# A change to a kernel

A Trainium2 kernel in Tile. Each change is traced through the code before it is run; then its result is given, and at the end why.

## The inputs

From the reference program:

~~~python
D_MODEL = 1024
BATCH = 1
SEQ = 512
DEPTH = 2
GROUP_W = D_MODEL // 2
HEAD_DIM = 64
N_HEADS = GROUP_W // HEAD_DIM
D_MIX = 3 * GROUP_W
NORM_EPS = 1e-6
DECAY_LORA = 64
ICL_LORA = 64
RWKV_IN = 3 * GROUP_W + DECAY_LORA + ICL_LORA
GN_EPS = 64e-5
CONV_W = 4
LRU_C = 8.0
Q_LORA = D_MODEL // 4
KV_LORA = D_MODEL // 8
QK_NOPE = 64
QK_ROPE = 32
V_DIM = HEAD_DIM
ROPE_BASE = 10000.0
Q_BLOCK = 128
SPLITS = (RWKV_IN, GROUP_W, GROUP_W, GROUP_W, Q_LORA, KV_LORA, QK_ROPE, GROUP_W)
D_IN = RWKV_IN + GROUP_W + GROUP_W + GROUP_W + Q_LORA + KV_LORA + QK_ROPE + GROUP_W
kernel_name = "hybrid_rwkv7_rglru_mla_heads"
~~~

The reference program's inputs, by name, type and shape:

~~~text
x: float32 [1, 512, 1024]
ln_g: float32 [2, 1024]
w_in: float32 [2, 1024, 4128]
rwkv_mu: float32 [2, 1664]
rwkv_w0: float32 [2, 512]
rwkv_w2: float32 [2, 64, 512]
rwkv_a0: float32 [2, 512]
rwkv_a2: float32 [2, 64, 512]
rwkv_k_k: float32 [2, 512]
rwkv_k_a: float32 [2, 512]
rwkv_r_k: float32 [2, 8, 64]
rwkv_lnx_g: float32 [2, 512]
rwkv_lnx_b: float32 [2, 512]
lru_conv_w: float32 [2, 4, 512]
lru_conv_b: float32 [2, 512]
lru_ga_w: float32 [2, 8, 64, 64]
lru_ga_b: float32 [2, 512]
lru_gx_w: float32 [2, 8, 64, 64]
lru_gx_b: float32 [2, 512]
lru_lam: float32 [2, 512]
lru_out_g: float32 [2, 512]
mla_q_norm_g: float32 [2, 256]
mla_w_uq: float32 [2, 256, 768]
mla_kv_norm_g: float32 [2, 128]
mla_w_ukv: float32 [2, 128, 1024]
mla_out_g: float32 [2, 512]
w_out: float32 [2, 1536, 1024]
final_g: float32 [1024]
~~~

## The kernel

This version passes the check below. Parts that the changes do not touch are left out, as marked.

~~~python
from contextlib import ExitStack
import concourse.bass as bass
import concourse.tile as tile
from concourse import mybir
from concourse._compat import with_exitstack
F32 = mybir.dt.float32
F32R = mybir.dt.float32r
BF16 = mybir.dt.bfloat16
I32 = mybir.dt.int32
AF = mybir.ActivationFunctionType
ALU = mybir.AluOpType
AX = mybir.AxisListType
PSUM = bass.MemoryType.PSUM
T = 512
D = 1024
DEPTH = 2
NH = 8
EPS = 1e-6
GN_EPS = 64e-5
LAT = 416
NEG = -1e30
EH = 0.6065306597126334
_VEC = [
    ("mu", 13), ("w0", 4), ("a0", 4), ("k_k", 4), ("k_a", 4), ("r_k", 4), ("lnx_g", 4), ("lnx_b", 4),
    ("cw", 16), ("cb", 4), ("ga_b", 4), ("gx_b", 4), ("lam", 4), ("out_g", 4), ("mla_g", 4), ("qn_g", 2), ("kvn_g", 1), ("ln_g", 8),
]
VO = {}
_o = 0
for _n, _c in _VEC:
    VO[_n] = _o
    _o += _c
NV = _o
_CST = [("ident", 128), ("amask", 128), ("cen", 128)]
CO = {}
_o = 0
for _n, _c in _CST:
    CO[_n] = (_o, _o + _c)
    _o += _c
NCST = _o
@with_exitstack
def body(ctx, tc, x, wc, wl, wo, w2a2, gagx, wuq, wukv, vec, ln_g, fin_g, cst, out, depth=DEPTH):
    nc = tc.nc
    V, A, G = nc.vector, nc.scalar, nc.gpsimd
    P1 = ctx.enter_context(tc.tile_pool(name="p1", bufs=1))
    SB = ctx.enter_context(tc.tile_pool(name="sb", bufs=1))
    PS = ctx.enter_context(tc.tile_pool(name="ps", bufs=1, space=PSUM))
    DR = ctx.enter_context(tc.tile_pool(name="dr", bufs=1, space=bass.MemoryType.DRAM))
    cnt = [0]
    QS, QH = "sssssussussu", "sssus,ssssu,uuu,u sssus,ssssu,uuu,u sssus,ssssu,uuu,u u,uuu,uu,uuuuuuuu"
    BN = (2, 2, 0, 0)
    ORD1 = "M0 L0 L1 C0 M1 C1 P0 L2 O0 M2 U1 O1 C2 U2 P1 L3 M3 C3 U0 P2 O2"
    ORD2 = "G0 U3 G1 P3 G2 Z0 Z1 O3 G3 X0 f4 Z2 f0 f1 J0 f2 J1 K0 f3 V0 K1 V1 f5 V2 V3"
    ORD3 = "B0 H0 H1 H2 H3 A3 H4 H5 H6 H7 N0 A2 B1 g0 g1 R0 t0 t6 t1 t2 t4 Y0 t5 t3 t7 T0 g2 g3 T1"
    LO = "0ig12uw3yvcm"
    Q1 = "aoooottttaaaooookvvqvkqvkqkqqqqq"
    WA, WB, WC, WD = 4, 2, 2, 5
    def tl(tag, shape, dt=F32, bufs=1):
        cnt[0] += 1
        return SB.tile(list(shape), dt, tag=tag, name=f"{tag}_{cnt[0]}", bufs=bufs)
    def g2(shape=(128, 512)):
        return tl("g2", shape, F32, bufs=11)
    def c2(shape=(128, 512), dt=F32):
        return tl("c2", shape, dt, bufs=7)
    def c4(shape, dt=F32):
        return tl("c4", shape, dt, bufs=10)
    def c8(shape):
        return tl("c8", shape, F32, bufs=1)
    def am(shape):
        return tl("am", shape, F32, bufs=2)
    def sm(shape):
        return tl("sm", shape, F32, bufs=24)
    def ps(shape=(128, 512)):
        cnt[0] += 1
        return PS.tile(list(shape), F32, tag="ps", name=f"ps_{cnt[0]}", bufs=2)
    def ck(shape=(128, 512)):
        cnt[0] += 1
        return PS.tile(list(shape), F32, tag="ck", name=f"ck_{cnt[0]}", bufs=2)
    def acc(shape=(128, 512)):
        cnt[0] += 1
        return PS.tile(list(shape), F32, tag="acc", name=f"acc_{cnt[0]}", bufs=4)
    def spill():
        cnt[0] += 1
        return DR.tile([128, 512], F32, name=f"dr_{cnt[0]}")
    last = [None]
    cur = [None]
    SETS = {"S": "sigmoid_and_others", "E": "natural_log_exp_and_others", "Q": "sqrt_and_others"}
    NOSYNC = mybir.DependencyInfo(mybir.DependencyClass.NoSync, mybir.DependencyReason.DATA)
    def chained(ins):
        ins = getattr(ins, "ins", ins)
        if last[0] is not None:
            tc.add_manual_dep(ins, last[0].name, NOSYNC, reason="table order")
        last[0] = ins
    PE = nc.tensor
    def act(out, in_, func, **kw):
        st = {AF.Sigmoid: "S", AF.Tanh: "S", AF.Sqrt: "Q"}.get(func, "E")
        if cur[0] != st:
            chained(A.preload_act_table_set(SETS[st]))
            cur[0] = st
        chained(A.activation(out=out, in_=in_, func=func, **kw))
    def copy(out, in_, **kw):
        i = A.activation(out=out, in_=in_, func=AF.Copy, **kw)
        return getattr(i, "ins", i)
    C = P1.tile([128, NCST], F32, name="C")
    xv = x.rearrange("(n p) d -> p n d", p=128)
    hsrc = {(tt, n): xv[:, tt, n * 512:(n + 1) * 512] for tt in range(4) for n in range(2)}
    h, hss, hg, xn = {}, {}, {}, {}
    def norm_gains(g):
        gb = c4([128, D])
        nc.sync.dma_start(out=gb, in_=g.partition_broadcast(128))
        return gb
    def x_load(tt):
        h[tt] = c4([128, D])
        for n in range(2):
            nc.sync.dma_start(out=h[tt][:, n * 512:(n + 1) * 512], in_=hsrc[tt, n])
    vecs = P1.tile([128, DEPTH, NV], F32, name="vecs")
    cmk = g2([128, 2, 128])
    raws, gb0 = {}, c4([128, D])
    def raw_weights(j, hf):
        raws[j, hf] = tl("wr", [128, 512], F32, bufs=3)
        nc.sync.dma_start(out=raws[j, hf], in_=wc[0, j, :, 4 * hf:4 * hf + 4, :].rearrange("p k c -> p (k c)"))
    loads = {
        "i": lambda: nc.sync.dma_start(out=C[:, 0:128], in_=cst[:, 0:128]),
        "v": lambda: nc.sync.dma_start(out=vecs, in_=vec),
        "c": lambda: nc.sync.dma_start(out=C[:, 128:NCST], in_=cst[:, 128:NCST]),
        "g": lambda: nc.sync.dma_start(out=gb0, in_=ln_g[0].partition_broadcast(128)),
        "m": lambda: nc.sync.dma_start(out=cmk, in_=cst[:, NCST + 1280:NCST + 1536].rearrange("p (a b) -> p a b", a=2)),
        "u": lambda: raw_weights(12, 0),
        "w": lambda: raw_weights(12, 1),
        "y": lambda: raw_weights(0, 0),
    }
    for t in LO:
        x_load(int(t)) if t.isdigit() else loads[t]()
    def cc(n):
        return C[:, CO[n][0]:CO[n][1]]
    ident, amask, cen = cc("ident"), cc("amask"), cc("cen")
    bones = P1.tile([128, 128], F32R, name="bones")
    cmask = P1.tile([128, 128], F32, name="cmask")
    ones2 = P1.tile([128, 2], F32, name="ones2")
    G.memset(ones2, 1.0)
    smask = P1.tile([128, 8, 64], F32, name="smask")
    G.memset(smask, 1.0)
    G.memset(smask[:, :, 0:1], 0.0)
    omu = P1.tile([128, DEPTH, 13], F32, name="omu")
    def rsqrt(ms, shape, tag=None):
        y, t = [tl(tag, shape, bufs=2) if tag else sm(shape) for _ in range(2)]
        V.tensor_scalar(out=y.bitcast(I32), in0=ms.bitcast(I32), scalar1=1, scalar2=None, op0=ALU.logical_shift_right)
        V.tensor_scalar(out=y.bitcast(I32), in0=y.bitcast(I32), scalar1=-1.0, scalar2=float(0x5F3759DF), op0=ALU.mult, op1=ALU.add)
        for _ in range(3):
            V.tensor_tensor(out=t, in0=y, in1=y, op=ALU.mult)
            V.scalar_tensor_tensor(out=t, in0=t, scalar=-0.5, in1=ms, op0=ALU.mult, op1=ALU.mult)
            V.scalar_tensor_tensor(out=y, in0=t, scalar=1.5, in1=y, op0=ALU.add, op1=ALU.mult)
        return y
    def f(ap):
        return ap.bitcast(F32)
    def split(src, H, L, eng_l=None):
        copy(H, src)
        return (eng_l or V).tensor_tensor(out=L, in0=src, in1=f(H), op=ALU.subtract)
    behind, hc = [], {}
    wn = [0]
    wmod = [4]
    def weights(src, n=512, raw=None):
        if raw is None:
            raw = tl("wr", [128, n], F32, bufs=3)
            nc.sync.dma_start(out=raw, in_=src)
        H = tl("wH", [128, n], F32R, bufs=4)
        L = tl("wL", [128, n], F32R, bufs=4)
        wn[0] += 1
        i = copy(H, raw)
        if behind:
            tc.add_manual_dep(i, behind.pop(0).name, NOSYNC, reason="issue order")
        (V if wn[0] % wmod[0] == 0 else G).tensor_tensor(out=L, in0=raw, in1=f(H), op=ALU.subtract)
        return H, L
    def mm3(o, a, b, start, stop):
        PE.matmul(o, a[0], b[0], start=start, stop=False)
        PE.matmul(o, a[0], b[1], start=False, stop=False)
        PE.matmul(o, a[1], b[0], start=False, stop=stop)
    def h_half(tt, n):
        if n == 0:
            hss[tt] = sm([128, 2])
        junk = g2()
        A.activation(out=junk, in_=h[tt][:, n * 512:(n + 1) * 512], func=AF.Square, scale=1.0 / 32.0, accum_out=hss[tt][:, n:n + 1])
    def h_rstd(tt):
        ms = sm([128, 1])
        V.scalar_tensor_tensor(out=ms, in0=hss[tt][:, 0:1], scalar=EPS, in1=hss[tt][:, 1:2], op0=ALU.add, op1=ALU.add)
        return rsqrt_ln(ms, [128, 1])
    def rsqrt_ln(ms, shape):
        y, t = sm(shape), sm(shape)
        act(y, ms, AF.Ln)
        act(y, y, AF.Exp, scale=-0.5)
        V.tensor_tensor(out=t, in0=y, in1=y, op=ALU.mult)
        V.scalar_tensor_tensor(out=t, in0=t, scalar=-0.5, in1=ms, op0=ALU.mult, op1=ALU.mult)
        V.scalar_tensor_tensor(out=y, in0=t, scalar=1.5, in1=y, op0=ALU.add, op1=ALU.mult)
        return y
    sp8 = P1.tile([128, DEPTH, 4], F32, name="sp8")
    nsp8 = P1.tile([128, DEPTH, 4], F32, name="nsp8")
# ... lines 196 to 198 left out
        V.scalar_tensor_tensor(out=l0, in0=lam, scalar=-1.0, in1=lam, op0=ALU.mult, op1=ALU.min)
        act(l1, l0, AF.Exp)
        V.tensor_scalar(out=l2, in0=l1, scalar1=2.0, scalar2=None, op0=ALU.add)
        V.reciprocal(out=l3, in_=l2)
        V.tensor_tensor(out=l1, in0=l1, in1=l3, op=ALU.mult)
        V.tensor_tensor(out=l2, in0=l1, in1=l1, op=ALU.mult)
        V.tensor_scalar(out=l3, in0=l2, scalar1=1.0 / 17.0, scalar2=1.0 / 15.0, op0=ALU.mult, op1=ALU.add)
# ... lines 206 to 208 left out
        V.tensor_tensor(out=l3, in0=l3, in1=l1, op=ALU.mult)
        V.tensor_scalar(out=l0, in0=lam, scalar1=-1.0, scalar2=0.0, op0=ALU.mult, op1=ALU.max)
        V.scalar_tensor_tensor(out=l0, in0=l3, scalar=2.0, in1=l0, op0=ALU.mult, op1=ALU.add)
        V.tensor_scalar(out=sp8, in0=l0, scalar1=8.0, scalar2=None, op0=ALU.mult)
        V.tensor_scalar(out=nsp8, in0=l0, scalar1=-8.0, scalar2=None, op0=ALU.mult)
    def norm_start(l, gb):
        xn[l] = (tl("xH", [128, 8, T], F32R), tl("xL", [128, 8, T], F32R), gb)
    def norm_gain(l, tt, n):
        hg[tt, n] = g2()
        (G, V)[n].tensor_tensor(out=hg[tt, n], in0=h[tt][:, n * 512:(n + 1) * 512], in1=xn[l][2][:, n * 512:(n + 1) * 512], op=ALU.mult)
    def norm_tile(l, tt):
# ... lines 220 to 222 left out
        for j in range(2):
# ... lines 224 to 231 left out
            for k in range(4):
                PE.transpose(p[:, k, :], src[:, k * 128:(k + 1) * 128], ident)
            xh = xH[:, 4 * j:4 * j + 4, c]
            hc[tt] = copy(xh, p)
            i = V.tensor_tensor(out=xL[:, 4 * j:4 * j + 4, c], in0=p, in1=f(xh), op=ALU.subtract)
        return i
    ov = out.rearrange("(n p) d -> p n d", p=128)
    def final_tile(tt):
        rs = h_rstd(tt)
        for n in range(2):
            y = hg[tt, n]
            if n:
                V.tensor_scalar(out=y, in0=y, scalar1=rs, scalar2=None, op0=ALU.mult)
            else:
                copy(y, y, scale=rs)
            (nc.sync, nc.scalar)[n].dma_start(out=ov[:, tt, n * 512:(n + 1) * 512], in_=y)
    def one_layer(l):
        def vc(n, j):
            o = VO[n] + j
            return vecs[:, l, o:o + 1]
        xH, xL, _ = xn[l]
        def xk(k):
            return xH[:, k, :], xL[:, k, :]
        def proj(j, halves=False):
            if halves:
                o = acc()
                W = [weights(wc[l, j, :, 4 * hf:4 * hf + 4, :].rearrange("p k c -> p (k c)"), raw=raws.pop((j, hf), None)) for hf in range(2)]
# ... lines 259 to 269 left out
        def proj_parts(j):
            o = acc()
            def part(hf):
                H, L = weights(wc[l, j, :, 4 * hf:4 * hf + 4, :].rearrange("p k c -> p (k c)"))
                for k in range(4):
                    s = slice(k * 128, (k + 1) * 128)
                    kk = 4 * hf + k
                    mm3(o, (H[:, s], L[:, s]), xk(kk), kk == 0, kk == 7)
            return o, [lambda: part(0), lambda: part(1)]
        def gate_raw(j, o=None):
            o = o or proj(j)
            z = g2()
            copy(z, o)
            return z
        def silu(z):
            s = g2()
            act(s, z, AF.Sigmoid)
            G.tensor_tensor(out=z, in0=z, in1=s, op=ALU.mult)
            return z
        def gate(j, o=None):
            return silu(gate_raw(j, o))
        def token_sums(sq):
            o = ck([128, 8])
            for tt in range(4):
                PE.matmul(o[:, 2 * tt:2 * tt + 2], sq[:, tt * 128:(tt + 1) * 128], ones2, start=True, stop=True)
            return o
        def mix_rstd(s, root=rsqrt):
            ms = sm([128, 8])
            V.tensor_scalar(out=ms, in0=s, scalar1=1.0 / 512.0, scalar2=EPS, op0=ALU.mult, op1=ALU.add)
            return root(ms, [128, 8])
        def ysplit(y, eng=None):
            t = c4([128, 2, T], F32R)
            split(y, t[:, 0, :], t[:, 1, :], eng or V)
            return t
        def out_steps(m, y):
            W, os = {}, {}
            def step(n, tt, k):
                if tt == 0 and k == 0:
                    W[n] = [weights(wo[l, m, n, :, i, :]) for i in range(4)]
                if k == 0:
                    os[n, tt] = tl("hp", [128, 512], bufs=3), acc()
                    nc.sync.dma_start(out=os[n, tt][0], in_=hsrc[tt, n])
                hp, o = os[n, tt]
# ... lines 313 to 320 left out
        def out_parts(m, y, rs):
            os = {}
            def part(n, k):
                if k == 0:
                    for tt in range(4):
                        os[tt] = tl("hp", [128, 512], bufs=3), acc()
                        nc.sync.dma_start(out=os[tt][0], in_=hsrc[tt, n])
                W = weights(wo[l, m, n, :, k, :])
# ... lines 329 to 338 left out
        def out_proj(m, y, rs, final):
# ... lines 340 to 344 left out
            for n in range(2):
                hps, os = {}, {}
                def start(tt):
                    hps[tt] = tl("hp", [128, 512], bufs=3)
                    nc.sync.dma_start(out=hps[tt], in_=hsrc[tt, n])
                    os[tt] = acc()
                def mm(tt, k, W):
                    c = slice(tt * 128, (tt + 1) * 128)
                    mm3(os[tt], (y[k][:, 0, c], y[k][:, 1, c]), W, k == 0, k == 3)
                def finish(tt):
                    o, hp = os[tt], hps[tt]
                    if final and n == 0:
                        h[tt] = c4([128, D])
                    hv = h[tt][:, n * 512:(n + 1) * 512] if final else hp
                    if rs is None:
# ... lines 360 to 371 left out
                if final and n == 1:
                    W = [weights(wo[l, m, n, :, k, :]) for k in range(4)]
# ... lines 374 to 378 left out
                else:
                    for tt in range(4):
                        start(tt)
                    for k in range(4):
                        W = weights(wo[l, m, n, :, k, :])
                        for tt in range(4):
                            mm(tt, k, W)
                        if k == 1 and callable(rs):
                            rs = rs()
                    for tt in range(4):
                        finish(tt)
        wmod[0] = WD
        def mixed(j, halves=False):
            o = proj(j, halves)
            pd = tl("hp", [128, T + 1], bufs=3)
            G.memset(pd[:, 0:1], 0.0)
            copy(pd[:, 1:T + 1], o, scale=vc("mu", j))
            m = g2()
            V.scalar_tensor_tensor(out=m, in0=o, scalar=omu[:, l, j:j + 1], in1=pd[:, 0:T], op0=ALU.mult, op1=ALU.add)
            return m
        w2, wa, wlo = c4([128, 2, T], F32R), c4([128, 2, T], F32R), c4([128, 2, T], F32R)
        lo, hi = slice(0, 64), slice(64, 128)
        for i, rr in enumerate((lo, hi)):
            wf = g2()
            nc.sync.dma_start(out=wf, in_=w2a2[l, i])
            copy(w2[:, i, :], wf)
            G.tensor_tensor(out=wlo[:, i, :], in0=wf, in1=f(w2[:, i, :]), op=ALU.subtract)
        m = mixed(12, True)
        act(m[lo], m[lo], AF.Tanh)
        for i, (rr, ro) in enumerate(((lo, hi), (hi, lo))):
            split(m[rr], wa[rr, i, :], wa[ro, i, :])
        AM = [am([128, 32, 128]) for _ in range(2)]
        UV = tl("UV", [128, 4, 8, 128])
        PC = tl("PC", [128, 4, 8], bufs=2)
        BT, AR, bonus = [], [], []
        def head_sums(s):
            H, L = c2(dt=F32R), c2(dt=F32R)
            split(s, H, L)
            o = ps()
            PE.matmul(o, bones, H, start=True, stop=False)
            PE.matmul(o, bones, L, start=False, stop=True)
            return o
        def ch8(ap):
            return ap.rearrange("p (c s) -> p c s", c=8)
        def ch42(ap, par):
            return ap.rearrange("p (c e s) -> p c e s", c=4, e=2)[:, :, par, :]
        sig, mix = {}, {}
        def low_rank(p):
            c = slice(p * 128, (p + 1) * 128)
            for i, (n, rr) in enumerate((("w0", lo), ("a0", hi))):
                o = ps()
                PE.matmul(o, w2[:, i, c], wa[:, i, :], start=True, stop=False)
                PE.matmul(o, wlo[:, i, c], wa[:, i, :], start=False, stop=True)
                s = g2()
                act(s, o, AF.Sigmoid, bias=vc(n, p))
                sig[n, p] = s
        def mixes(p):
            mix[p] = mixed(p, p == 0), mixed(4 + p), mixed(8 + p)
        def chain(p):
            r, k, v = mix[p]
            cl, a = sig["w0", p], sig["a0", p]
            V.tensor_tensor_scan(out=cl, data0=smask.rearrange("p c s -> p (c s)"), data1=cl, initial=0.0, op0=ALU.mult, op1=ALU.add)
            pw = g2([128, 8, 65])
            G.memset(pw[:, :, 0:1], 1.0)
            act(pw[:, :, 1:65], ch8(cl), AF.Exp, scale=-EH)
            Q = cl
            act(Q, cl, AF.Exp, scale=EH)
            sq = c2()
            A.activation(out=sq, in_=k, func=AF.Square, scale=vc("k_k", p))
            o = head_sums(sq)
            V.tensor_scalar(out=sq, in0=o, scalar1=1e-24, scalar2=None, op0=ALU.max)
            y, t = g2(), c2()
            act(y, sq, AF.Ln, scale=65536.0)
            act(y, y, AF.Exp, scale=-0.5)
            V.tensor_tensor(out=t, in0=y, in1=y, op=ALU.mult)
            V.scalar_tensor_tensor(out=t, in0=t, scalar=-32768.0, in1=sq, op0=ALU.mult, op1=ALU.mult)
            V.scalar_tensor_tensor(out=y, in0=t, scalar=1.5, in1=y, op0=ALU.add, op1=ALU.mult)
            kk = y
            V.scalar_tensor_tensor(out=kk, in0=k, scalar=vc("k_k", p), in1=y, op0=ALU.mult, op1=ALU.mult)
            ar = c4([128, 2, T])
            V.scalar_tensor_tensor(out=ch8(ar[:, 0, :]), in0=ch8(kk), scalar=-256.0, in1=pw[:, :, 0:64], op0=ALU.mult, op1=ALU.mult)
            b = kk
            V.scalar_tensor_tensor(out=b, in0=kk, scalar=256.0, in1=a, op0=ALU.mult, op1=ALU.mult)
            V.tensor_scalar(out=a, in0=a, scalar1=1.0, scalar2=vc("k_a", p), op0=ALU.subtract, op1=ALU.mult)
            V.scalar_tensor_tensor(out=k, in0=a, scalar=1.0, in1=k, op0=ALU.add, op1=ALU.mult)
            G.tensor_tensor(out=ch8(ar[:, 1, :]), in0=ch8(r), in1=pw[:, :, 1:65], op=ALU.mult)
            copy(PC[:, p, :], pw[:, :, 64])
            bk = c4([128, 8, 2, 64])
            for par in range(2):
                G.tensor_tensor(out=bk[:, par::2, par, :], in0=ch42(b, par), in1=ch42(Q, par), op=ALU.mult)
                G.tensor_tensor(out=bk[:, par::2, 1 - par, :], in0=ch42(k, par), in1=ch42(Q, par), op=ALU.mult)
            AR.append(ar)
            mix[p] += (bk,)
        def bonus_term(p):
            r, k, v, _ = mix[p]
            bo = r
            V.scalar_tensor_tensor(out=bo, in0=r, scalar=vc("r_k", p), in1=k, op0=ALU.mult, op1=ALU.mult)
            o = head_sums(bo)
            V.tensor_tensor(out=bo, in0=o, in1=v, op=ALU.mult)
            A.activation(out=bo, in_=bo, func=AF.Identity, bias=vc("lnx_b", p))
            bd = spill()
            nc.sync.dma_start(out=bd, in_=bo)
            bonus.append(bd)
        def products(p):
            ar, bk = AR[p], mix[p][3]
            for par in range(2):
                os = ps([128, 4, 128]), ck([128, 4, 128])
                for cp in range(4):
                    for e in range(2):
                        rr = slice(e * 64, (e + 1) * 64)
                        ch = 2 * cp + par
                        PE.matmul(os[e][:, cp, :].rearrange("p (x s) -> p x s", x=2), bk[rr, ch, :, :].rearrange("p x s -> p (x s)"),
                                  ar[rr, :, ch * 64:(ch + 1) * 64], start=True, stop=True)
                for e in range(2):
                    V.tensor_tensor(out=AM[par][:, p * 8 + e * 4:p * 8 + e * 4 + 4, :], in0=os[e],
                                    in1=amask.unsqueeze(1).to_broadcast([128, 4, 128]), op=ALU.mult)
            bt = c4([128, 8, 128])
            for j in range(2):
                o = ps()
                for i in range(4):
                    PE.transpose(o[:, i * 128:(i + 1) * 128], bk[:, 4 * j + i, :, :].rearrange("p x s -> p (x s)"), ident)
                copy(bt[:, 4 * j:4 * j + 4, :].rearrange("p a b -> p (a b)"), o)
            BT.append(bt)
        def values(p):
            v = mix[p][2]
            o = ps([128, 4, 128])
            for cp in range(4):
                PE.matmul(o[64:128, cp, :], v[:, (2 * cp) * 64:(2 * cp + 1) * 64], cen, start=True, stop=True)
                PE.matmul(o[0:64, cp, :], v[:, (2 * cp + 1) * 64:(2 * cp + 2) * 64], cen, start=True, stop=True)
            copy(UV[64:128, p, 0::2, :], o[64:128])
            copy(UV[0:64, p, 1::2, :], o[0:64])
        gza = []
        steps = {"L": low_rank, "M": mixes, "C": chain, "O": bonus_term, "P": products, "U": values}
        def run(order):
            for s in order.split():
                steps[s[0]](int(s[1]))
        run(ORD1)
        if l == 0:
            decay_rates()
        wmod[0] = WA
        gza = []
        def gate_a(p):
            z = gate(13 + p)
            zd = spill()
            nc.sync.dma_start(out=zd, in_=z)
            gza.append(zd)
        steps["G"] = gate_a
        gz = []
        steps["Z"] = lambda j: gz.append(gate(21 + j))
        yb = []
        stb = {}
        gw = tl("w2", [128, 2, 4, 64])
        nc.sync.dma_start(out=gw, in_=gagx[l])
        st = {}
        def lru_a(*js, o=None):
            for j in js:
                o = o or proj(17 + j)
                ub = g2([128, T + 3])
                G.memset(ub[:, 0:3], 0.0)
                copy(ub[:, 3:], o)
                xc = g2()
                A.activation(out=xc, in_=o, func=AF.Identity, scale=vc("cw", 12 + j), bias=vc("cb", j))
                for t in range(3):
                    V.scalar_tensor_tensor(out=xc, in0=ub[:, t:t + T], scalar=vc("cw", 4 * t + j), in1=xc, op0=ALU.mult, op1=ALU.add)
                gt = []
                for w in range(2):
                    o = ps()
                    for e in range(2):
                        hr = slice(64 * e, 64 * e + 64)
                        PE.matmul(o[hr, :], gw[hr, w, j, :], xc[hr, :], start=True, stop=True)
                    s = g2()
                    act(s, o, AF.Sigmoid, bias=vc("gx_b" if w else "ga_b", j))
                    gt.append(s)
                G.tensor_tensor(out=gt[1], in0=gt[1], in1=xc, op=ALU.mult)
                th = g2()
                act(th, gt[0], AF.Tanh, scale=sp8[:, l, j:j + 1])
                st[j] = (gt[0], gt[1], th)
                o = None
        def lru_b(*js):
            for j in js:
                a, bx, th = st[j]
                act(a, a, AF.Exp, scale=nsp8[:, l, j:j + 1])
                a2 = g2()
                G.tensor_tensor(out=a2, in0=a, in1=a, op=ALU.mult)
                V.scalar_tensor_tensor(out=a2, in0=a2, scalar=1.0, in1=th, op0=ALU.add, op1=ALU.mult)
                V.tensor_scalar(out=a2, in0=a2, scalar1=1.0e-34, scalar2=None, op0=ALU.max)
                st[j] += (a2,)
            for j in js:
                a, bx, th, a2 = st[j]
                act(a2, a2, AF.Sqrt)
                G.tensor_tensor(out=bx, in0=bx, in1=a2, op=ALU.mult)
                hs = th
                V.tensor_tensor_scan(out=hs, data0=a, data1=bx, initial=0.0, op0=ALU.mult, op1=ALU.add)
                sq = a2
                if j == 0:
                    stb[0] = tl("sqn", [128, T])
                    A.activation(out=stb[0], in_=hs, func=AF.Square)
                else:
                    A.activation(out=sq, in_=hs, func=AF.Square)
                    G.tensor_tensor(out=stb[0], in0=stb[0], in1=sq, op=ALU.add)
                V.scalar_tensor_tensor(out=hs, in0=hs, scalar=vc("out_g", j), in1=gz[j], op0=ALU.mult, op1=ALU.mult)
                yb.append(hs)
        inv = {}
        def substitute():
            X = c4([128, 32, 32])
            for q in range(4):
                par, blk = q // 2, q % 2
                rows = slice(32 * q, 32 * q + 32)
                V.transpose(out=X[rows].rearrange("p t s -> p (t s)"), in_=AM[par][rows, :, blk * 32:(blk + 1) * 32].rearrange("p s t -> p t s"))
            tm = tl("xt", [128, 240])
            for k in range(1, 31):
                n = 31 - k
                tv = tm[:, 0:n * k].rearrange("p (t s) -> p t s", t=n)
                V.tensor_tensor(out=tv, in0=X[:, k + 1:32, k:k + 1].to_broadcast([128, n, k]),
                                in1=X[:, k:k + 1, 0:k].to_broadcast([128, n, k]), op=ALU.mult)
                V.tensor_tensor(out=X[:, k + 1:32, 0:k], in0=X[:, k + 1:32, 0:k], in1=tv, op=ALU.add)
            V.memset(X.rearrange("p t s -> p (t s)")[:, 0:1024:33], 1.0)
            X1 = inv["X1"] = c4([128, 32, 32])
            V.transpose(out=X1.rearrange("p s y -> p (s y)"), in_=X.rearrange("p t s -> p s t"))
            TT = inv["T"] = c8([128, 32, 64])
            for q in range(4):
                par, blk = q // 2, q % 2
                rows = slice(32 * q, 32 * q + 32)
                if blk == 1:
                    G.memset(TT[rows, :, 0:32], 0.0)
                V.transpose(out=TT[rows, :, blk * 32:(blk + 1) * 32].rearrange("p s t -> p t s"), in_=X[rows].rearrange("p t s -> p (t s)"))
        def corner_left(hf):
            go = ck([128, 16, 32])
            for i in range(16):
                for par in range(2):
                    r0 = slice(64 * par, 64 * par + 32)
                    r1 = slice(64 * par + 32, 64 * par + 64)
                    sy = 16 * hf + i
                    PE.matmul(go[r1, i, :], AM[par][r0, sy, 32:64], inv["X1"][r0, :, sy], start=True, stop=True)
            gs = inv[hf] = c2([128, 16, 32])
            for par in range(2):
                r1 = slice(64 * par + 32, 64 * par + 64)
                copy(gs[r1], go[r1])
        def corner_right(hf):
            xo, TT = ck([128, 16, 32]), inv["T"]
            for i in range(16):
                for par in range(2):
                    r0 = slice(64 * par, 64 * par + 32)
                    r1 = slice(64 * par + 32, 64 * par + 64)
                    PE.matmul(xo[r0, i, :], inv[hf][r1, i, :], TT[r1, 16 * hf + i, 32:64], start=True, stop=True)
            for par in range(2):
                r0 = slice(64 * par, 64 * par + 32)
                copy(TT[r0, 16 * hf:16 * hf + 16, 32:64], xo[r0])
        R0 = []
        def a_values(p):
            wmod[0] = WB
            if p == 0:
                R0.extend(c4([128, 4, 4, 64]) for _ in range(2))
            o = ck([128, 8, 64])
            for e in range(2):
                for cp in range(4):
                    for par in range(2):
                        kr_ = slice(64 * (1 - par), 64 * (1 - par) + 64)
                        ur = slice(64 * par, 64 * par + 64)
                        PE.matmul(o[ur, e * 4 + cp, :], AM[par][kr_, p * 8 + e * 4 + cp, 0:64], UV[kr_, p, 2 * cp + par, e * 64:(e + 1) * 64],
                                  start=True, stop=True)
            for e in range(2):
                copy(R0[e][:, p, :, :], o[:, 4 * e:4 * e + 4, :])
        PX = {}
        def fill(n):
            if n % 2 == 0:
                PX[n // 2] = proj_parts((24, 17, 18)[n // 2])
            PX[n // 2][1][n % 2]()
            if n == 1:
                gz.append(gate(24, PX[0][0]))
            elif n % 2:
                lru_a(n // 2 - 1, o=PX[n // 2][0])
        steps.update({"X": lambda _: substitute(), "J": corner_left, "K": corner_right, "V": a_values, "f": fill})
        yts = []
        vr = tl("vr", [128, 4, 4, 2])
        S = [None] * 8
        def chunk(ch):
            cp, par = ch // 2, ch % 2
            ur = slice(64 * par, 64 * par + 64)
            rt = None
            if ch:
                rt = c2([128, 2, 4, 64])
                uo = [ck([128, 4, 64]) for _ in range(2)]
                for p in range(4):
                    for e in range(2):
                        hr = slice(64 * e, 64 * e + 64)
                        PE.matmul(uo[e][ur, p, :], AR[p][hr, 0, ch * 64:(ch + 1) * 64], S[ch][hr, p, :], start=True, stop=True)
                for e in range(2):
                    V.tensor_tensor(out=rt[ur, e, :, :], in0=uo[e][ur, :, :], in1=R0[e][ur, :, cp, :], op=ALU.add)
            to = ck([128, 2, 4, 64])
            for e in range(2):
                for p in range(4):
                    r = rt[ur, e, p, :] if ch else R0[e][ur, p, cp, :]
                    PE.matmul(to[ur, e, p, :], inv["T"][ur, p * 8 + e * 4 + cp, :], r, start=True, stop=True)
            copy(UV[ur, :, ch, 0:64], to[ur, 0])
            V.tensor_copy(out=UV[ur, :, ch, 64:128], in_=to[ur, 1])
            if ch < 7:
                so = ck([128, 4, 64])
                for p in range(4):
                    for e in range(2):
                        hr = slice(64 * e, 64 * e + 64)
                        hc = slice(e * 64, (e + 1) * 64)
                        PE.matmul(so[hr, p, :], BT[p][:, ch, hc], UV[:, p, ch, hc], start=True, stop=True)
                sn = S[ch + 1] = tl("S", [128, 4, 64], bufs=3)
                pc = PC[:, :, ch:ch + 1].to_broadcast([128, 4, 64])
                if ch:
                    V.tensor_tensor(out=sn, in0=so, in1=S[ch], op=ALU.add)
                    V.tensor_tensor(out=sn, in0=sn, in1=pc, op=ALU.mult)
                else:
                    V.tensor_tensor(out=sn, in0=so, in1=pc, op=ALU.mult)
            if par == 0:
                return
            yt = c2([128, 4, 2, 64])
            sq = c2([128, 4, 2, 64])
            yo = [ck([128, 4, 64]) for _ in range(2)]
            for p in range(4):
                for e, q in ((0, 0), (1, 1), (0, 1), (1, 0)):
                    hr, uq, c = slice(64 * e, 64 * e + 64), slice(64 * q, 64 * q + 64), 2 * cp + q
                    if c:
                        PE.matmul(yo[e][uq, p, :], AR[p][hr, 1, c * 64:(c + 1) * 64], S[c][hr, p, :], start=p == 0, stop=False)
            for e in range(2):
                hc = slice(e * 64, (e + 1) * 64)
                for p in range(4):
                    for q in range(2):
                        uq, c = slice(64 * q, 64 * q + 64), 2 * cp + q
                        PE.matmul(yo[e][uq, p, :], AM[q][:, p * 8 + e * 4 + cp, 64:128], UV[:, p, c, hc], start=c == 0 and p == 0, stop=p == 3)
            for e in range(2):
                V.tensor_copy(out=yt[:, :, e, :], in_=yo[e])
                A.activation(out=sq[:, :, e, :], in_=yo[e], func=AF.Square)
            V.tensor_reduce(out=vr[:, cp, :, :], in_=sq, axis=AX.X, op=ALU.add)
            yts.append(yt)
        def group_norm():
            V.tensor_scalar(out=vr, in0=vr, scalar1=1.0 / 64.0, scalar2=GN_EPS, op0=ALU.mult, op1=ALU.add)
            rs = rsqrt(vr, [128, 4, 4, 2], "vr2")
            for cp in range(4):
                V.tensor_tensor(out=yts[cp], in0=yts[cp], in1=rs[:, cp].unsqueeze(3).to_broadcast([128, 4, 2, 64]), op=ALU.mult)
        lat, ln_t, gzc = {}, {}, []
        misc = {}
        def lat_products(kk):
            wmod[0] = WC
            if kk == 0:
                lat.update((tt, acc([128, LAT])) for tt in range(4))
                ktab = misc["k"] = tl("xt", [128, 2, 4, 32])
                nc.sync.dma_start(out=ktab, in_=cst[:, NCST + 1024:NCST + 1280].rearrange("p (e n c) -> p e n c", e=2, n=4))
            W = weights(wl[l, :, kk, :], LAT)
            for tt in range(4):
                c = slice(tt * 128, (tt + 1) * 128)
                mm3(lat[tt], (xH[:, kk, c], xL[:, kk, c]), W, kk == 0, kk == 7)
        def latents(part):
            if part == 0:
                for tt in range(4):
                    ln_t[tt] = g2([128, 448])
                    copy(ln_t[tt][:, 0:LAT], lat[tt])
                return
            kcos, ksin = misc["k"][:, 0], misc["k"][:, 1]
# ... lines 734 to 742 left out
            for tt in range(4):
                q = ln_t[tt]
                V.tensor_scalar(out=q[:, 0:256], in0=q[:, 0:256], scalar1=rl[:, tt, 0:1], scalar2=None, op0=ALU.mult)
                V.tensor_scalar(out=q[:, 256:384], in0=q[:, 256:384], scalar1=rl[:, tt, 1:2], scalar2=None, op0=ALU.mult)
                a, b = tl("ro", [128, 32], bufs=4), tl("ro", [128, 32], bufs=4)
                V.tensor_tensor(out=a, in0=q[:, 384:416], in1=kcos[:, tt, :], op=ALU.mult)
                for d in range(2):
# ... lines 750 to 752 left out
        def b_sums(_):
            misc["rsb"] = mix_rstd(token_sums(stb[0]))
        def b_split(_):
            yb[:] = [ysplit(y) for y in yb]
# ... lines 757 to 760 left out
        rsb = misc["rsb"]
        qtab = c4([128, 2, T])
        nc.sync.dma_start(out=qtab, in_=cst[:, NCST:NCST + 1024].rearrange("p (e t) -> p e t", e=2))
        latT = {}
        def lat_step(s):
            p = ps()
            if s == 3:
                for tt in range(4):
                    PE.transpose(p[0:64, tt * 128:(tt + 1) * 128], ln_t[tt][:, 384:448], ident)
                latT[3] = p
                return
            for tt in range(4):
                PE.transpose(p[:, tt * 128:(tt + 1) * 128], ln_t[tt][:, s * 128:(s + 1) * 128], ident)
            H, L = (lambda t: (t[:, 0, :], t[:, 1, :]))(c4([128, 2, T], F32R))
            gv = vc("qn_g", s) if s < 2 else vc("kvn_g", 0)
            copy(H, p, scale=gv)
            V.scalar_tensor_tensor(out=L, in0=p, scalar=gv, in1=f(H), op0=ALU.mult, op1=ALU.subtract)
            latT[s] = H, L
        ya = []
        def ya_step(p):
            bo, zz = g2(), g2()
            nc.sync.dma_start(out=bo, in_=bonus[p])
            nc.sync.dma_start(out=zz, in_=gza[p])
            G.tensor_tensor(out=bo, in0=bo, in1=zz, op=ALU.mult)
            o = ps()
            for cp in range(4):
                PE.transpose(o[:, cp * 128:(cp + 1) * 128], yts[cp][:, p, :, :].rearrange("p a b -> p (a b)"), ident)
            V.scalar_tensor_tensor(out=zz, in0=o, scalar=vc("lnx_g", p), in1=zz, op0=ALU.mult, op1=ALU.mult)
            V.tensor_tensor(out=zz, in0=zz, in1=bo, op=ALU.add)
            ya.append(ysplit(zz))
        op1 = out_parts(1, yb, rsb)
        WW = {}
        seqs = {"t": [lambda s=s: lat_step(s) for s in range(4)], "a": [lambda p=p: ya_step(p) for p in range(4)], "o": op1}
        K2 = am([128, 4, 2, T])
        def key_step(p):
# ... lines 796 to 799 left out
            s = slice(p * 128, (p + 1) * 128)
            mm3(o, (WK[0][:, s], WK[1][:, s]), latT[2], True, True)
            copy(K2[0:64, p, 0, :], o[0:64, :])
            copy(K2[64:128, p, 1, :], o[64:128, :])
            if p == 0:
                copy(K2[64:128, 0, 0, :], kr[0:64, :])
                copy(K2[0:64, 0, 1, :], kr[0:64, :])
            else:
                V.tensor_copy(out=K2[64:128, p, 0, :], in_=K2[64:128, 0, 0, :])
# ... lines 809 to 811 left out
        PT = uvt[:, 1, :].rearrange("p (k t) -> p k t", k=4)
        def value_step(tt):
            if tt == 0:
                WW["v"] = weights(wukv[l, :, 512:1024])
            WV = WW["v"]
            c = slice(tt * 128, (tt + 1) * 128)
            o = ps()
            mm3(o, (latT[2][0][:, c], latT[2][1][:, c]), WV, True, True)
            copy(Vt[:, tt, :, :].rearrange("p h i -> p (h i)"), o)
        qT = am([128, 8, T])
        def query_step(h):
            hh, i = h // 4, h % 4
            if i == 0:
                WW["q"] = [weights(wuq[l, hh, :, k, :]) for k in range(2)]
            WQ = WW["q"]
            o = acc()
            s = slice(i * 128, (i + 1) * 128)
            for k in range(2):
                mm3(o, (WQ[k][0][:, s], WQ[k][1][:, s]), latT[k], k == 0, k == 1)
            V.tensor_tensor(out=qT[:, h, :], in0=o, in1=qtab[:, i % 2, :], op=ALU.mult)
# ... lines 832 to 838 left out
        def score_steps(p):
            if p % 2:
                big = c8([128, 4, T])
                pb = [c2()] + [big[:, i, :] for i in range(4)]
            else:
                pb = [c2() for _ in range(5)]
            P = {}
# ... lines 846 to 850 left out
            def step(e, qt):
                n, i = (qt + 1) * 128, 4 * e + qt
                hd = 2 * p + e
                o = acc()
                PE.matmul(o[:, 0:n], qT[:, hd, qt * 128:n], K2[:, p, e, 0:n], start=True, stop=True)
                V.tensor_tensor(out=o[:, qt * 128:n], in0=o[:, qt * 128:n], in1=cmask, op=ALU.add)
                V.tensor_reduce(out=nm[:, i:i + 1], in_=o[:, 0:n], axis=AX.X, op=ALU.max, negate=True)
                pm = P[e, qt]
                act(pm[:, 0:n], o[:, 0:n], AF.Exp, bias=nm[:, i:i + 1], accum_out=su[:, i:i + 1])
                rc = sm([128, 1])
                V.reciprocal(out=rc, in_=su[:, i:i + 1])
                V.tensor_scalar(out=pm[:, 0:n], in0=pm[:, 0:n], scalar1=rc, scalar2=None, op0=ALU.mult)
            return [lambda e=e, qt=qt: step(e, qt) for qt in range(4) for e in range(2)]
        def heads(p, fill):
            ot = ck()
            for kt in range(4):
                n = (4 - kt) * 128
                pts = []
                for e in range(2):
                    o = ps()
                    for qt in range(kt, 4):
                        PE.transpose(o[:, (qt - kt) * 128:(qt - kt + 1) * 128], Pm[p][e, qt][:, kt * 128:(kt + 1) * 128], ident)
                    pt = PT[:, 2 * (kt % 2) + e, :]
                    copy(pt[:, 0:n], o[:, 0:n])
                    pts.append(pt)
                fill[kt]()
                for e in range(2):
                    PE.matmul(ot[e * 64:(e + 1) * 64, kt * 128:T], Vt[:, kt, 2 * p + e, :], pts[e][:, 0:n], start=(kt == 0), stop=(kt == 3))
            if p == 0:
                A.activation(out=stc, in_=ot, func=AF.Square)
# ... lines 881 to 889 left out
        def emit(s):
            for t in s:
                q = ahead if t == "s" else units
                if q:
                    q.pop(0)()
# ... lines 895 to 901 left out
        emit("u" * 32)
        out_proj(2, [ysplit(y) for y in yc], lambda: mix_rstd(token_sums(stc), rsqrt_ln), True)
    norm_start(0, gb0)
    for tt in range(4):
# ... lines 906 to 916 left out
def _constants():
# ... lines 918 to 925 left out
    cmask = np.where(p[None, :] <= p[:, None], 0.0, NEG).astype(f32)
    inv = (f32(10000.0) ** (-np.arange(16, dtype=f32) * f32(2.0) / f32(32.0))).astype(f32)
    ang = np.arange(T, dtype=f32)[:, None] * inv[None, :]
    cos, sin = np.cos(ang).astype(f32), np.sin(ang).astype(f32)
    c2, s2 = np.concatenate([cos, cos], 1), np.concatenate([-sin, sin], 1)
# ... lines 931 to 942 left out
def _layout(i):
# ... lines 944 to 946 left out
    L = DEPTH
# ... lines 948 to 964 left out
    def ch(a, n):
        return a.reshape(L, n, 128).transpose(2, 0, 1)
# ... lines 967 to 979 left out
_ORDER = ["x", "wc", "wl", "wo", "w2a2", "gagx", "wuq", "wukv", "vec", "ln_g", "fin_g", "cst"]
def kernel(**inputs):
    import numpy as _np
    import concourse.bacc as _bacc
    import concourse.tile as _tile
    from concourse import mybir as _mybir
    from concourse.bass_utils import run_bass_kernel_spmd as _run
# ... lines 987 to 989 left out
    for name in _ORDER:
        a = lay[name]
        arrays[f"in_{name}_dram"] = a
        args.append(nc.dram_tensor(f"in_{name}_dram", a.shape, _mybir.dt.from_np(a.dtype), kind="ExternalInput").ap())
    args.append(nc.dram_tensor("out_0_dram", (T, D), F32, kind="ExternalOutput").ap())
# ... lines 995 to 999 left out
~~~

## The check

Each version is built for the chip and then run in the instruction-level simulator with its race detector on. The run must end, and the outputs must be finite and agree with the reference within bounds. A version can fail by a data race, a semaphore race, a deadlock, NaN or inf, wrong values, a read of memory that it has not written, or a refusal by the build. The simulator fills memory that was never written with NaN and refuses most reads of bytes that still belong to an earlier tile. Tile gives a tile its slot at its first write; tiles of one tag take their slots in the order in which the code first writes them, while other ready work may be reordered; a deadlock over slots is found when the kernel is built. The race detector takes semaphore waits and drains, with what follows from them, as order. Queue order serves between TensorE's matmuls and transposes, except in the row-tile case below; on another engine it does not order a compute instruction's write after an earlier compute instruction's read, whatever the distance. It also counts as data races, when nothing orders them, two engines on one PSUM bank and 32-partition quadrant, reads included; two matmuls from different row tiles of one tiling mode into one bank and quadrant; and two Pool instructions in which different Q7 cores both read or both write the same 16 partitions, the cores being counted from each operand's start partition. A wait on an engine's compute instruction covers its earlier compute instructions. Most reads of SBUF or PSUM bytes last written under another tensor's name are refused, padding included.

## Change 1, to the kernel above

~~~diff
--- before.py
+++ after.py
@@ -72,9 +72,19 @@
     def ps(shape=(128, 512)):
         cnt[0] += 1
         return PS.tile(list(shape), F32, tag="ps", name=f"ps_{cnt[0]}", bufs=2)
+    cks = PS.tile([128, 2, 512], F32, tag="ck", name="ck", bufs=1)
+    ckn = [0]
     def ck(shape=(128, 512)):
-        cnt[0] += 1
-        return PS.tile(list(shape), F32, tag="ck", name=f"ck_{cnt[0]}", bufs=2)
+        ckn[0] += 1
+        n = 1
+        for s in shape[1:]:
+            n *= s
+        o = cks[:, ckn[0] % 2, 0:n]
+        if len(shape) == 3:
+            return o.rearrange("p (a b) -> p a b", a=shape[1])
+        if len(shape) == 4:
+            return o.rearrange("p (a b c) -> p a b c", a=shape[1], b=shape[2])
+        return o
     def acc(shape=(128, 512)):
         cnt[0] += 1
         return PS.tile(list(shape), F32, tag="acc", name=f"acc_{cnt[0]}", bufs=4)
@@ -492,6 +502,13 @@
                 for e in range(2):
                     V.tensor_tensor(out=AM[par][:, p * 8 + e * 4:p * 8 + e * 4 + 4, :], in0=os[e],
                                     in1=amask.unsqueeze(1).to_broadcast([128, 4, 128]), op=ALU.mult)
+                if p == 0 and par == 0:
+                    inv["D"] = c8([128, 2, 32, 32])[:, 0]
+                for d in (p,):
+                    for blk in range(2):
+                        q = 2 * par + blk
+                        rows = slice(32 * q, 32 * q + 32)
+                        copy(inv["D"][rows, :, 8 * d:8 * d + 8].rearrange("p t s -> p s t"), AM[par][rows, 8 * d:8 * d + 8, blk * 32:(blk + 1) * 32])
             bt = c4([128, 8, 128])
             for j in range(2):
                 o = ps()
@@ -508,6 +525,7 @@
             copy(UV[64:128, p, 0::2, :], o[64:128])
             copy(UV[0:64, p, 1::2, :], o[0:64])
         gza = []
+        inv = {}
         steps = {"L": low_rank, "M": mixes, "C": chain, "O": bonus_term, "P": products, "U": values}
         def run(order):
             for s in order.split():
@@ -578,30 +596,29 @@
                     G.tensor_tensor(out=stb[0], in0=stb[0], in1=sq, op=ALU.add)
                 V.scalar_tensor_tensor(out=hs, in0=hs, scalar=vc("out_g", j), in1=gz[j], op0=ALU.mult, op1=ALU.mult)
                 yb.append(hs)
-        inv = {}
         def substitute():
-            X = c4([128, 32, 32])
-            for q in range(4):
-                par, blk = q // 2, q % 2
-                rows = slice(32 * q, 32 * q + 32)
-                V.transpose(out=X[rows].rearrange("p t s -> p (t s)"), in_=AM[par][rows, :, blk * 32:(blk + 1) * 32].rearrange("p s t -> p t s"))
+            X, X0 = cks.rearrange("p a (t s) -> p (a t) s", s=32), c4([128, 32, 32])
+            V.transpose(out=X0.rearrange("p t s -> p (t s)"), in_=inv["D"].rearrange("p t s -> p (t s)"))
+            V.tensor_copy(out=X, in_=X0)
+            TT = inv["T"] = c8([128, 32, 64])
+            for q in (1, 3):
+                G.memset(TT[32 * q:32 * q + 32, :, 0:32], 0.0)
             tm = tl("xt", [128, 240])
             for k in range(1, 31):
                 n = 31 - k
                 tv = tm[:, 0:n * k].rearrange("p (t s) -> p t s", t=n)
-                V.tensor_tensor(out=tv, in0=X[:, k + 1:32, k:k + 1].to_broadcast([128, n, k]),
+                V.tensor_tensor(out=tv, in0=X0[:, k + 1:32, k:k + 1].to_broadcast([128, n, k]),
                                 in1=X[:, k:k + 1, 0:k].to_broadcast([128, n, k]), op=ALU.mult)
                 V.tensor_tensor(out=X[:, k + 1:32, 0:k], in0=X[:, k + 1:32, 0:k], in1=tv, op=ALU.add)
             V.memset(X.rearrange("p t s -> p (t s)")[:, 0:1024:33], 1.0)
             X1 = inv["X1"] = c4([128, 32, 32])
             V.transpose(out=X1.rearrange("p s y -> p (s y)"), in_=X.rearrange("p t s -> p s t"))
-            TT = inv["T"] = c8([128, 32, 64])
+            TD = inv["TD"] = c4([128, 32, 32])
+            V.transpose(out=TD.rearrange("p s t -> p t s"), in_=X.rearrange("p t s -> p (t s)"))
             for q in range(4):
-                par, blk = q // 2, q % 2
                 rows = slice(32 * q, 32 * q + 32)
-                if blk == 1:
-                    G.memset(TT[rows, :, 0:32], 0.0)
-                V.transpose(out=TT[rows, :, blk * 32:(blk + 1) * 32].rearrange("p s t -> p t s"), in_=X[rows].rearrange("p t s -> p (t s)"))
+                blk = q % 2
+                V.tensor_copy(out=TT[rows, :, blk * 32:(blk + 1) * 32], in_=TD[rows])
         def corner_left(hf):
             go = ck([128, 16, 32])
             for i in range(16):
~~~

### Trace

1. The diff, in order.
 - `cks`: one PSUM tile [128, 2, 512] F32, tag "ck", `bufs=1`. `ck()` now returns a view of `cks[:, ckn[0] % 2, 0:n]`, not a new tile.
 - `products`: new tile `inv["D"]`, tag c8, and ScalarE copies from `AM[par]` into it.
 - `inv = {}` moves up, before `steps`.
 - `substitute`: `X` becomes a view of both `cks` banks. `X0` (c4) holds the original. `TT` is created earlier with its memsets. `X0` replaces `X` as `in0` of the product. `TD` (c4) takes one full transpose, and four VectorE copies fill `TT`.

2. PSUM space. `cks` has 2*512*4 = 4096 bytes per partition, 2 banks. ps has 2, acc has 4, total 8 of 8 banks, as with two one-bank ck tiles. Each view starts on a bank boundary and has at most 512 columns: the default 512, `[128, 4, 128]` 512, `[128, 16, 32]` 512, `[128, 8, 64]` 512, `[128, 2, 4, 64]` 512, `[128, 4, 64]` 256, `[128, 8]` 8. No matmul crosses a bank. The 3-D and 4-D rearranges match the shapes that callers index.

3. Is a live view overwritten now that rotation is by counter? The third `ck()` call lands on the first one's bank.
 - `products`: one ck per `par`, read by the mask multiply before the next call.
 - `corner_left(0)`: written, copied to `gs`, done. The same holds for `corner_right` and `a_values`.
 - `chunk(0)`: `to` is copied to UV, then `so` is read into `sn`. `chunk(1)`: `uo[0]`, `uo[1]` are two banks, both read by the adds into `rt` before `to` is written. Then come `to`, `so`, and the two `yo`, adjacent calls and so different banks. `chunk(7)`: no `so`; `yo` again gets both banks, and `to` has been read already.
 - `token_sums`: `mix_rstd` reads it at once.
 - `heads`: `ot` stays open over four `fill[kt]()` calls. One ck call inside would take the other bank; two would return to `ot`'s bank. The printed candidates for fills use other tags: `score_steps`, `query_step` and `out_steps` use acc, `ya_step`, `lat_step` and `value_step` use ps, and `head_sums` uses ps. `token_sums(stc)` is called through `out_proj` after `emit("u" * 32)`. The parts of `out_parts`, `key_step` and `heads` that would show every allocation are left out, so this stays a small residue.

4. Does losing the tile release lose an order? Every reuse of a bank is now a same-tensor WAR or WAW in program order, which Tile tracks, with any same-bank pair of two engines serialised. TensorE against TensorE across row tiles of one tiling mode in one bank and quadrant needs more, since only queue order applies there. Take K0 (rows r1 into quadrants 0 and 2) followed by V0 in the same bank (64-row operands into those quadrants), though 32-row and 64-row operands are not of one tiling mode. V0's first matmul writes columns 0:64, which ScalarE's `copy(TT[r0, ...], xo[r0])` reads, so it waits for that read, which itself waited for K0's matmuls. In `chunk`, `to` follows `uo`'s reads by VectorE; its first matmul starts at column 0 of the same partitions. Later columns follow it in the queue. Closed by the intervening readers.

5. Written bits. `yo` uses `start=p == 0`. The Trainium skill's PSUM page says that such a matmul clears the bits of the bank over the quadrants written, and that VectorE writes change no bits. So p = 1..3 find clear bits and overwrite, whatever the bank held before, X's data included. For c = 0 the AM matmul with p == 0 starts the group. No stale value enters.

6. Is D complete before its transpose? `inv["D"][rows, :, 8 * d:8 * d + 8].rearrange("p t s -> p s t")` takes `AM[par][rows, 8 * d:8 * d + 8, blk * 32:(blk + 1) * 32]`, so D[i, t, sys] = AM[i, sys, t]. par 0 gives rows 0:32 and 32:64, par 1 gives 64:96 and 96:128. P0 fills systems 0:8, P1 8:16, P2 16:24, P3 24:32. P3 stands before X0 in ORD2. AM for those systems is written just above, by VectorE at `p * 8 + e * 4`, for both e. All 1024 columns of `[:, 0]` are written; the other half of the c8 tile is never read.

7. c8 has one slot of 8 KiB; D asks 2*32*32*4 = 8192 bytes, `TT` 32*64*4 = 8192, so the tag does not grow. D is first written at P0 and last read by the first transpose of `substitute`. `TT`'s memsets come after that transpose in the code, so its slot request can be met. In layer 1, D follows layer 0's last `big`, all of whose readers stand earlier in the code. No cycle.

8. c4 has ten slots. At X0: AR 4, BT 4; `w2`, `wa`, `wlo` ended with L3 and the bk tiles end with P3. `X0` makes 9, `X1` makes 10. Would `TD` be an eleventh? `X0`'s last read is the product at k = 30, before `X1` and `TD` in the code, so `TD` takes `X0`'s slot: 8 + X1 + TD = 10. At V0, R0 needs two: `X1` is last read in J1, and `TD` in the TT copies, both before V0. It fits with nothing to spare.

9. The recurrence. Is `X0[:, k + 1:32, k:k + 1]` the value that `X` had? Step k updates columns 0:k. Column k changes only in steps above k, so at step k it still holds the original. k = 1: n = 30, column 1 untouched. k = 15: n = 16, columns 0:14 have changed through step 14 and column 15 has not. k = 30: n = 1, element [31, 30] original. The row operand X[k, 0:k] comes from the updated `X`, as before. The largest n*k is 240, the width of `tm`.

10. Operand legality. The product has `in0` in SBUF and `in1` in PSUM; the sum has `in0` X in PSUM and `tv` in SBUF. Each has one PSUM input, which the Trainium skill's PSUM page requires of VectorE. Writes are F32, 4 bytes. The `"p a (t s) -> p (a t) s"` view merges strides 512 = 16*32, so it is contiguous over the two banks and the stride-33 memset stays on diagonals: its last element is 31*33 = 1023. The skill says that one instruction may read several banks; it does not say the same outright for a VectorE write, though it limits only a matmul to one. GpSimd touches only `TT`, in SBUF.

11. The transposes. First: block t of D has 32 partitions i and 32 systems, giving X0[sys, t, i] per quadrant, the same map as the old four calls. Last: `TD.rearrange("p s t -> p t s")` receives block t transposed, giving TD[i, sys, t]. `TT[rows, :, blk * 32:(blk + 1) * 32]` then takes `TD[rows]` in the same partitions. q = 0, 2 fill columns 0:32; q = 1, 3 fill 32:64; the memsets fill 0:32 for q = 1, 3; `corner_right` fills 32:64 for q = 0, 2. `TT` is complete before `chunk` reads it.

12. X against its neighbours. J0's matmuls write a bank that both VectorE transposes read in full; the overlap makes them wait. f4 between them uses acc, and its `lru_a` ps. The first `tensor_copy` into X covers all 1024 columns, so it waits for P3's matmuls and mask reads in both banks. The two memsets by Pool write disjoint partitions.

13. `inv` is bound before `run(ORD1)`, so `products` finds it, and no later line rebinds it. Its keys "D", "TD", "T", "X1", 0 and 1 do not clash.

14. Weighing. No certain fault was found. The riskiest new access is `X` living in both ck banks under the shared name `cks`; it is closed by program-order tracking in one tensor and by no ck call falling inside `substitute`. The remaining doubts are `ot` over unseen fills and the two-bank VectorE write. The forecast is a pass.

Verdict before the run: it passes the check (chance of passing: 82 in 100).

### Result

The version passed the check.

## Why change 1 passed

A near version deadlocked:

~~~text
DeadlockException: Deadlock detected!
Tile hp_550_3079 (needed by I-3081, InstDMACopy from kernel.py::337) is waiting for a slot of tag 'hp' of pool 'sb' (bufs=3); all of that tag's slots are held by hp_544_3070, hp_546_3073, hp_548_3076.
Tile c4_376_1917 (needed by I-1935, InstActivation from kernel.py::111) is waiting for a slot of tag 'c4' of pool 'sb' (bufs=10); all of that tag's slots are held by c4_109_513, c4_145_674, c4_150_713, c4_200_922, c4_205_971, c4_246_1145, c4_251_1194, c4_287_1378, c4_336_1645, c4_375_1916.
[cut]
~~~

From that version to this one:

~~~diff
--- before.py
+++ after.py
@@ -638,5 +638,5 @@
                     r0 = slice(64 * par, 64 * par + 32)
                     r1 = slice(64 * par + 32, 64 * par + 64)
-                    PE.matmul(xo[r0, i, :], inv[hf][r1, i, :], inv["TD"][r1, 16 * hf + i, :], start=True, stop=True)
+                    PE.matmul(xo[r0, i, :], inv[hf][r1, i, :], TT[r1, 16 * hf + i, 32:64], start=True, stop=True)
             for par in range(2):
                 r0 = slice(64 * par, 64 * par + 32)
~~~

The tightest place is tag `c4`, ten slots. After `substitute`, the four AR and four BT tiles, `X1` and `TD` fill all ten. `a_values(0)` then first-writes the two `R0` tiles. `ORD2` runs "J1 K0 f3 V0 K1", so both `X1` and `TD` must have had their last read before V0. `X1` ends in J1. `TD` ends in `V.tensor_copy(out=TT[rows, :, blk * 32:(blk + 1) * 32], in_=TD[rows])`, because `corner_right` reads `TT[r1, 16 * hf + i, 32:64]`. `TT` is the c8 tile that the chunks need anyway, so it costs no c4 slot.

The near version read `inv["TD"]` in that matmul. K1 comes after V0, so `TD` stayed live while `R0` needed two slots and only `X1`'s was free. The message fits: an activation, I-1935, needs c4_376, which waits for a slot while ten tiles hold the tag. The adjacent pair c4_375 and c4_376 are likely the two `R0` tiles, and c4_336 likely `TD`. The `hp` wait is likely a consequence. The slot rule is in the check's text, the lifetimes in the code, and the message confirms the full tag.

The trace in hindsight. The forecast was right. Step 8 decided it: 8 + X1 + TD = 10, and both gone before V0. It did not note that K1 follows V0, which is what makes the choice of `TT` matter.
Step 4 is false in "followed by V0 in the same bank": K0 and V0 are successive `ck()` calls, so they alternate banks. V0 shares J1's bank, and J1's `copy(gs[r1], go[r1])` is the intervening reader.
Step 12 is false in "f4 between them uses acc, and its `lru_a` ps": `fill(4)` is even and runs only a projection part; `lru_a` runs in f3 and f5.
Step 3 rested partly on left-out lines for `ot`. The result settles that doubt for the checker, and the build's acceptance of the two-bank VectorE write; on the chip that write is not run.

To carry over. When a change adds a tile to a tag that is already full, list its last reader in the interleaved step order, and check that this reader precedes the next first write that needs the slot, as with `TD` before V0 while K1 comes after it.
